# A change to a kernel

A Trainium2 kernel in raw Bass. Each change is traced through the code before it is run; then its result is given, and at the end why.

## The inputs

From the reference program:

~~~python
D_MODEL = 1024
BATCH = 1
SEQ = 256
DEPTH = 1
FOURIER_GROUPS = 4
FOURIER_GROUP_DIM = 128
D_FOURIER = FOURIER_GROUPS * FOURIER_GROUP_DIM
D_CONV = D_MODEL
CONV_WIDTH = 3
N_BRANCHES = 2
D_IN_PROJ = D_FOURIER + 3 * D_CONV + N_BRANCHES * D_MODEL
N_EXPERTS = 16
EC_CAPACITY = 2
D_EXPERT = 2048
N_MOD = 6
RMS_EPS = 1e-6
PLE_DIM = 256
EPS = 1e-6
LRU_WIDTH = 1024
LRU_BLOCKS = 8
LRU_BLOCK = LRU_WIDTH // LRU_BLOCKS
LRU_CONV = 4
LRU_C = 8.0
N_HEADS = 8
HEAD_DIM = 128
N_KV_HEADS = 2
GROUP = N_HEADS // N_KV_HEADS
ATTN_WIDTH = N_HEADS * HEAD_DIM
KV_WIDTH = N_KV_HEADS * HEAD_DIM
IDX_HEADS = 8
IDX_DIM = 64
TOPK_MAX = 256
Q_BLOCK = 128
N_BUCKETS = 32
MAX_DISTANCE = 128
D_FF = 3072
FFN_CONV = 3
IN_SPLITS = (LRU_WIDTH, LRU_WIDTH, ATTN_WIDTH, KV_WIDTH, KV_WIDTH,
             IDX_HEADS * IDX_DIM, IDX_DIM, IDX_HEADS, D_MODEL, D_MODEL)
IN_WIDTH = sum(IN_SPLITS)
DEPTH_3 = 2
N_MIXERS = 3
HEAD_DIM_3 = 64
N_HEADS_3 = D_MODEL // HEAD_DIM_3
D_FF_3 = 2816
def setup_inputs(seed=0):
    out = dict(first_inputs(seed))
    for name, value in second_inputs(seed + 1).items():
        if name != "x":
            out[name + "_2"] = value
    for name, value in third_inputs(seed + 2).items():
        if name != "x":
            out[name + "_3"] = value
    return out
def setup_inputs(seed=0):
    import zlib
    import numpy as np
    out = dict(_drawn_inputs(seed))
    spreads = {}
    factors = {'g_norm_mix': 3.415,
     'b_gate': 7.129,
     'g_norm_moe': 4.852,
     'b_router': 8.0,
     'lru_conv_b_2': 3.728,
     'lru_ba_2': 8.0,
     'lru_bx_2': 8.0,
     'q_norm_2': 7.429,
     'k_norm_2': 7.9,
     'ffn_conv_b_2': 8.0,
     'ple_norm_2': 6.779,
     'ffn1_norm_3': 8.0,
     'mix_norm_3': 8.0,
     'ffn2_norm_3': 8.0,
     'nsa_ck_pe_3': 8.0,
     'swa_sinks_3': 166.33,
     'final_norm_3': 186.408,
     'nsa_cv_pe_3': 8.0}
    for name, (base, spread) in spreads.items():
        noise = np.random.default_rng([zlib.crc32(name.encode()), seed]).standard_normal(out[name].shape)
        drawn = base * np.exp(spread * noise) if base else spread * noise
        out[name] = jnp.asarray(drawn.astype(out[name].dtype))
    for name, factor in factors.items():
        out[name] = (out[name] * factor).astype(out[name].dtype)
    return out
~~~

## The kernel

This version passes the check below. Parts that the changes do not touch are left out, as marked.

~~~python
from contextlib import ExitStack
import numpy as np
import concourse.bass as bass
from concourse import mybir
T, D = 256, 1024
P = 128
TT, DC = T // P, D // P
EPS = 1e-6
NEG = -1e30
# ... lines 10 to 15 stand in the diff
    tok = np.arange(T)
    parts = {}
# ... lines 18 to 21 left out
    cs = np.concatenate([np.cos(ang), -np.sin(ang)], 1) * norm
# ... lines 23 to 57 left out
    at, where, cols = 0, {}, []
# ... lines 59 to 79 left out
    at, where, rows = 0, {}, []
# ... lines 81 to 90 left out
        self.batch0, self.work0, self.slab0, self.kinds, self.times = {}, {}, {}, {}, {}
        self.slab0_body = {}
        self.batches = self.works = self.slabs = 0
        self.slab_end = []
    def add(self, name, kinds, frees=(), times=1, split=0):
# ... lines 96 to 99 left out
        self.batch0[name], self.work0[name], self.slab0[name] = self.batches, self.works, self.slabs
        self.kinds[name], self.times[name] = kinds, times
# ... lines 102 to 107 left out
    def done(self, name, i):
        return self.batch0[name] + i + 1
# ... lines 110 to 115 left out
def make_plan():
# ... lines 117 to 127 left out
    p.add("fourier_out", "WWWW", [3], split=1)
    p.add("mod9a", "W", [0])
# ... lines 130 to 148 stand in the diff
    p.add("q", "WWWW", [1, 3])
    p.add("lru_ri", "W" * 8, [7])
# ... lines 151 to 196 left out
def network(nc, dram, out, const_at, col_at, row_at):
# ... lines 198 to 201 left out
    plan = make_plan()
    ctx = ExitStack()
    def sb(name, shape):
        return ctx.enter_context(nc.sbuf_tensor(name, shape, fp32))
    twins = {}
    def twinned(name, shape):
        with nc.sbuf_tensor(name, shape, fp32) as plain:
            pass
        twins[name] = ctx.enter_context(nc.sbuf_tensor(f"{name}_r", shape, fp32r))
        return plain
    def sem(name):
        return ctx.enter_context(nc.semaphore(name))
# ... lines 214 to 216 left out
    ring = [twinned(f"ring{i}", [P, SLAB]) for i in range(NSLOT)]
    consts = sb("consts", [P, n_const])
    cols = sb("cols", [P, n_col])
    rows = sb("rows", [P, n_row])
    x = sb("x", [P, TT, D])
    xn = twinned("xn", [P, TT, D])
    hT = twinned("hT", [P, DC, T])
    AB, AC = twinned("AB", [P, 4096]), twinned("AC", [P, 4096])
    A = [twinned(f"A{i}", [P, 2048]) for i in range(9) if i not in (1, 2)]
    A[1:1] = [AC[:, 0:2048], AC[:, 2048:4096]]
    w_router = sb("w_router_sb", [P, DC, NE])
# ... lines 228 to 233 left out
    ones = sb("ones", [P, P])
    ones_mean = sb("ones_mean", [P, P])
    zeros = ctx.enter_context(nc.sbuf_tensor("zeros", [P, 512], bf16))
# ... lines 237 to 241 left out
    tmp = [sb(f"tmp{i}", [P, 512]) for i in range(4)]
    small = sb("small", [P, 640])
    c_pad = tmp[2][:, 0:256].rearrange("p (k m) -> p k m", m=32)
    def const(name, shape=None, **k):
        at, n = const_at[name]
        v = consts[:, at:at + n]
        return v.rearrange(shape, **k) if shape else v
    def col(name, i=0, n=1):
        return cols[:, col_at[name][0] + i:col_at[name][0] + i + n]
    def row(name):
        at, n = row_at[name]
        return rows[:, at:at + n]
    small_at = [0]
    def narrow(n):
        small_at[0] += n
        assert small_at[0] <= 640
        return small[:, small_at[0] - n:small_at[0]]
    ident = const("ident")
# ... lines 260 to 263 left out
    ss, ms, rstd = narrow(2), narrow(2), narrow(2)
# ... lines 265 to 267 left out
    modc = narrow(48)
    g_mix, g_moe = narrow(8), narrow(8)
    uf = A[0][:, 0:1024].rearrange("p (t n) -> p t n", t=TT)
    dft_v = A[1][:, :].rearrange("p (g n) -> p g n", g=4)
    f_v, f_b, f_cv, f_ga, f_gb, f_bc, f_z = (fm(A[i]) for i in (2, 3, 4, 5, 6, 1, 4))
    logit = narrow(32).rearrange("p (t e) -> p t e", t=TT)
    prob = narrow(32).rearrange("p (t e) -> p t e", t=TT)
    rmax, rsum = narrow(2), narrow(2)
    probT = tmp[0][0:NE, 0:T]
    probW = tmp[1][0:NE, 0:T]
    mask = tmp[2][0:NE, 0:T]
# ... lines 279 to 291 stand in the diff
    sq2 = fm(A[6])
    k2 = A[5][:, 0:512].rearrange("p (g t) -> p g t", g=2)
# ... lines 294 to 317 left out
    z_high, z_low = h_high, fm(twins["A4"])
    o_high, o_low = twins["hT"], fm(twins["A8"])
    def halves(name, s):
        pieces = split_areas(name, s)
        if len(pieces) == 1:
            at, area = pieces[0]
            n = area.shape[1] // 2
            pieces = [(at, area[:, 0:n]), (at + n, area[:, n:2 * n])]
        return pieces
    def split_areas(name, s):
# ... lines 328 to 334 stand in the diff
        if name in ("nsa_out", "swa_out"):
            a, b = (("A3", "A4"), ("A5", "A6"))[s]
# ... lines 337 to 379 left out
    bank = [ctx.enter_context(nc.psum_tensor(f"bank{i}", [P, 512], fp32)) for i in range(8)]
    acc = [[bank[0], bank[1]], [bank[2], bank[3]]]
# ... lines 382 to 387 stand in the diff
    fills_done = sem("fills_done")
    own = {"dve": sem("dve_own")}
    def filled(eng, name, i, it=0):
        eng.wait_ge(products_done, plan.done(name, i) + it * len(plan.kinds[name]))
    def loaded(eng, name, s, it=0):
        n = plan.slab0[name] + s
        per_pass = plan.slab0_body[name] // NSLOT * 32 if plan.times[name] > 1 else 0
        eng.wait_ge(slab_loaded[n % NSLOT], 32 * (n // NSLOT + 1) + it * per_pass)
        return ring[n % NSLOT]
    def split_number(name, s, it=0):
        return plan.split0[name] + s + 1 + it * plan.split_body[name]
    def work_bank(name, i):
        return bank[4 + plan.work(name, i) % 4]
    def copied(eng, name, i, it=0):
        w = plan.work(name, i)
        eng.wait_ge(bank_copied[w % 4], w // 4 + 1 + it * (plan.kinds[name].count("W") // 4))
    def frees(ins, name, i):
        return ins.then_inc(bank_copied[plan.work(name, i) % 4], 1)
    class Chain:
        def __init__(self, eng, which):
            self.eng, self.sem, self.n, self.off = eng, own[which], 0, 0
        def __call__(self, ins):
            ins.then_inc(self.sem, 1)
            self.n += 1
            self.eng.wait_ge(self.sem, self.n + self.off)
    def wide(a, dim, n):
        shape = list(a.shape)
        assert shape[dim] == 1
        shape[dim] = n
# ... lines 417 to 423 stand in the diff
             "low_ready", "high_norm", "h0_split", "y_high", "o_high", "hid_split", "cmp_x_ready", "cmp_in",
             "cmp_exp", "cmp_ready", "max3_ready", "exp3_done", "masks16_ready", "p3_ready", "out_ready",
             "out_stored", "low_norm", "r_diag", "r_summed", "r_row_ready", "rope_table")
    S = {n: sem(n) for n in names}
    NORMS = ["norm0", "norm1", "g_final", "norm2", "norm3", "norm4", "ffnorm0", "nsa_norm", "ffnorm1",
             "ffnorm2", "swa_norm", "ffnorm3", "final"]
# ... lines 430 to 436 stand in the diff
    block = ctx.enter_context(nc.Block())
    @block.sync
    def _(sp):
        def k_rows(w, c0, n):
            return w[:, c0:c0 + n].rearrange("(k p) n -> p k n", p=P)
        def two_halves(slot, src, n):
            dst = ring[slot][:, 0:8 * n].rearrange("p (k n) -> p k n", k=8)
            return [(dst[:, 4 * a:4 * a + 4, :], src[:, 4 * a:4 * a + 4, :]) for a in range(2)]
        def row_block(slot, w, r0, n):
            dst = ring[slot][:, 0:n * D].rearrange("p (k n) -> p k n", k=n)
# ... lines 447 to 449 left out
        def row_block_at(slot, w, r0, n):
            dst = ring[slot][:, 0:n * D].rearrange("p (k n) -> p k n", k=n)
            src = w[bass.ds(r0, n * P), :].rearrange("(k p) n -> p k n", p=P)
            h = n // 2
            return [(dst[:, 0:h, :], src[:, 0:h, :]), (dst[:, h:n, :], src[:, h:n, :])]
        def gate_up(slot, w, f0, width):
            dst = ring[slot][:, :].rearrange("p (k n) -> p k n", k=8)
            gate = w[:, bass.ds(f0, 256)].rearrange("(k p) n -> p k n", p=P)
            up = w[:, bass.ds(f0 + width, 256)].rearrange("(k p) n -> p k n", p=P)
# ... lines 459 to 464 stand in the diff
                sp.dma_start(dst, src).then_inc(slab_loaded[n % NSLOT], 16)
        def slot(name, s):
            return (plan.slab0[name] + s) % NSLOT
        def dense(name, w, n_slabs, c0=0):
            for s in range(n_slabs):
                load(name, s, two_halves(slot(name, s), k_rows(w, c0 + 512 * s, 512), 512))
        def loop(name, slab):
            body = plan.slab0_body[name]
            for s in range(body):
                load(name, s, slab(s, 0))
            with sp.Fori(1, plan.times[name]) as it:
                for s in range(body):
                    n = plan.slab0[name] + body + s
                    load(name, s, slab(s, it), after=plan.slab_end[n - NSLOT] + (it - 1) * len(plan.kinds[name]))
        def modulation(m):
            load(f"mod{m}a", 0, two_halves(slot(f"mod{m}a", 0), k_rows(dram("w_ada"), 512 * m, 512), 512))
# ... lines 481 to 488 left out
        load("fourier_out", 0, row_block(slot("fourier_out", 0), dram("w_fourier"), 0, 4))
# ... lines 490 to 507 stand in the diff
        dense("q", w_in2, 2, 2048)
        sl = slot("lru_ri", 0)
# ... lines 510 to 520 left out
            def slab(s, it):
                if s < 2:
                    return gate_up(slot(name, s), w_up, it * 512 + f0 + s * 256, width)
                return row_block_at(slot(name, s), w_down, it * 512 + f0, 4)
# ... lines 525 to 549 left out
        sl = slot("cmp_hid", 0)
# ... lines 551 to 565 left out
    def _(pe):
        mm = nc.tensor.matmul
        def open_bank(name, i, it=0):
            w = plan.work(name, i)
            if w >= 4:
                pe.wait_ge(bank_copied[w % 4], w // 4 + it * (plan.kinds[name].count("W") // 4))
            return bank[4 + w % 4]
        def slab(name, s, it=0):
            return loaded(pe, name, s, it)
        def split_slab(name, s, it=0):
# ... lines 576 to 582 left out
        def mm3(out_, lhs, rhs, start, stop):
            mm(out_, lhs[0], rhs[0], start=start, stop=False, skip_group_check=True)
            mm(out_, lhs[0], rhs[1], start=False, stop=False, skip_group_check=True)
            return mm(out_, lhs[1], rhs[0], start=False, stop=stop, skip_group_check=True)
        def h_parts(k, at=0, n=T):
            return h_high[:, k, at:at + n], h_low[:, k, at:at + n]
        def batch(ins):
            ins.then_inc(products_done, 1)
        def all_copied(name, idx):
            for i in idx:
                copied(pe, name, i)
        def normT(k, name):
            pe.wait_ge(S["xn_ready"], TT * k)
            for g in range(4):
                b = open_bank(name, g)
                for c in range(2):
                    for t in range(TT):
                        dst = b[:, c * T + t * P:c * T + (t + 1) * P]
                        chunk = slice((2 * g + c) * P, (2 * g + c + 1) * P)
                        if name == "norm1":
                            last = nc.tensor.transpose(dst, xn[:, t, chunk], ident)
# ... lines 604 to 612 stand in the diff
                        for c in range(2):
# ... lines 614 to 630 left out
        def feature_major(name, b0, s, src, n_k, n_f=4, stride=512, c0=0):
# ... lines 632 to 650 left out
        def token_major3(name, i, w, c0=256, n=256, stride=512):
            b = open_bank(name, i)
            for t in range(TT):
                for k in range(DC):
# ... lines 655 to 666 stand in the diff
            w = slab(name, s)
# ... lines 668 to 672 left out
        def clear_acc():
            for t in range(TT):
                for h in range(2):
                    mm(acc[t][h][:, :], zeros[:, 0:P], zeros[:, :], start=True, stop=False, skip_group_check=True)
        pe.wait_ge(fills_done, N_FILLS)
        pe.wait_ge(S["c_pad_ready"], 1)
        def modulation(m):
            w = slab(f"mod{m}a", 0)
            b = open_bank(f"mod{m}a", 0)
            for k in range(DC):
                j = 32 * (k % 4)
                last = mm(b[j:j + 32, :], c_pad[:, k, :], w[:, 512 * k:512 * k + 512], start=(k < 4),
                          stop=(k >= 4), tile_position=(0, j), skip_group_check=True)
            batch(last)
# ... lines 687 to 722 left out
        pe.wait_ge(inputs_loaded, N_INPUTS)
# ... lines 724 to 730 left out
        for s in range(2):
            feature_major3("conv_out", 2 * s, s, lambda k: (bc_high[:, k, :], bc_low[:, k, :]))
# ... lines 733 to 751 stand in the diff
            last = nc.tensor.transpose(b[0:NE, t * P:(t + 1) * P], prob[:, t, :], ident)
# ... lines 753 to 759 left out
        b = open_bank("slots", 0)
# ... lines 761 to 826 stand in the diff
            feature_major("lru_x", 2 * s, s, hT, DC)
        for s in range(2):
# ... lines 829 to 917 left out
        def gate_up_tile(name, i, w, j, it=0, parts=h_parts):
# ... lines 919 to 1164 left out
    def _(act):
        run = nc.scalar.activation
        def copy_out(name, i, dst, n=512, scale=1.0, rows_=P, it=0):
            filled(act, name, i, it)
            frees(run(dst, work_bank(name, i)[0:rows_, 0:n], ACT.Copy, scale=scale), name, i)
# ... lines 1170 to 1176 stand in the diff
                p = TT * h + t
                act.wait_ge(S["x_new"], x_parts(k, p + 1))
                run(acc[t][h][:, :], x[:, t, 512 * h:512 * h + 512], ACT.Square, scale=D ** -0.5,
                    accum_out=ss4[:, p:p + 1]).then_inc(S["squares_done"], 1)
# ... lines 1181 to 1194 left out
        def high(name, s, it=0):
            j = split_number(name, s) - 1
            if plan.times[name] == 1 and j >= 2 and not name.startswith("ffn"):
                act.wait_ge(products_done, plan.split_end[j - 2])
            w = loaded(act, name, s, it)
            for at, area in halves(name, s):
                run(area[:, :], w[:, at:at + area.shape[1]], ACT.Copy).then_inc(S["high_ready"], 1)
        def norm_out(name, gain, shift=None):
# ... lines 1203 to 1218 left out
        def modulation(m):
            copy_out(f"mod{m}a", 0, mod_part[:, :])
# ... lines 1221 to 1246 left out
        act.wait_ge(inputs_loaded, N_INPUTS)
        for s in range(10):
# ... lines 1249 to 1252 left out
            for half in range(2):
                if s < 4:
                    at = 4 * (s % 2) + 2 * half
                    dst = (f_v, f_b)[s // 2][:, at:at + 2, :]
                    copy_out(f"in{s}", half, dst.rearrange("p g t -> p (g t)"))
                if s >= 6:
                    i = 2 * (s - 6) + half
                    dst = (f_ga, f_gb)[i // 4]
                    two(f"in{s}", half, lambda f, b: run(dst[:, 2 * (i % 4) + f, :], b, ACT.Sigmoid,
                                                         bias=col("b_gate", 2 * i + f)))
            if s % 2 == 0:
                modulation(4 + s // 2)
# ... lines 1265 to 1290 stand in the diff
        act.wait_ge(S["lam_exp_in"], 1)
        run(sp_a, sp_a, ACT.Exp).then_inc(S["lam_exp_out"], 1)
# ... lines 1293 to 1507 left out
    def _(pool):
# ... lines 1509 to 1512 left out
        for dst, v in fills:
            nc.gpsimd.memset(dst, v).then_inc(fills_done, 1)
# ... lines 1515 to 1517 left out
        for dst, src in first:
            pool.dma_start(dst, src).then_inc(first_loaded, 16)
# ... lines 1520 to 1527 left out
        for dst, src in loads:
            pool.dma_start(dst, src).then_inc(inputs_loaded, 16)
        pool.wait_ge(fills_done, N_FILLS)
        def rsqrt(k):
            pool.wait_ge(S["mean_ready"], k + 1)
# ... lines 1533 to 1548 stand in the diff
            copied(pool, "bias", h)
        pool.dma_start(skew.rearrange("(p n) -> p n", p=P), bias_row[:, :, :].rearrange("p h j -> p (h j)"))\
            .then_inc(S["rows_out"], 16)
        pool.wait_ge(S["rows_out"], 16)
# ... lines 1553 to 1559 stand in the diff
    @block.vector
    def _(dve):
# ... lines 1562 to 1572 stand in the diff
        def normalise(k, rows=False):
            mean(k)
            for t in range(TT):
                dst, src = (xn, x[:, t, :]) if rows else (diag, ident)
                v.tensor_scalar(dst[:, t, :], src, rstd[:, t:t + 1], None, ALU.mult).then_inc(S["xn_ready"], 1)
        def low(name, s, it=0):
            slot = (plan.slab0[name] + s) % NSLOT
            for half, (at, area) in enumerate(halves(name, s)):
                dve.wait_ge(S["high_ready"], 2 * split_number(name, s, it) - 1 + half)
                part = slice(at, at + area.shape[1])
                ins = v.tensor_tensor(twins[f"ring{slot}"][:, part], ring[slot][:, part], area[:, :].bitcast(fp32),
                                      ALU.subtract)
            ins.then_inc(S["low_ready"], 1)
# ... lines 1586 to 1611 left out
        def x_updated(ins):
            ins.then_inc(S["x_new"], 1)
# ... lines 1614 to 1637 left out
        for dst, src in ((ident16[:, :], ident), (masks16[:, :, :].rearrange("p a s -> p (a s)"), masks_in)):
# ... lines 1639 to 1666 left out
        for half in range(2):
# ... lines 1668 to 1693 left out
            frees(v.tensor_tensor(f_z[:, two, :].rearrange("p c t -> p (c t)"), work_bank("fourier_out", i)[:, :],
                                  f_ga[:, two, :].rearrange("p c t -> p (c t)"), ALU.mult), "fourier_out", i)
        low("conv_out", 1)
        for i in range(4):
            filled(dve, "conv_out", i)
# ... lines 1699 to 1705 stand in the diff
            copied(dve, "conv_out", i)
# ... lines 1707 to 1711 left out
            v.tensor_tensor(z_low[:, two, :].rearrange("p c t -> p (c t)"), z, zh.bitcast(fp32), ALU.subtract)\
# ... lines 1713 to 1722 stand in the diff
                        link(v.tensor_tensor(tmp[t][:, :], acc[t][h][:, :], gate[:, 512 * h:512 * h + 512], ALU.mult))
# ... lines 1724 to 1744 stand in the diff
        dve.wait_ge(S["exp_ready"], 1)
        link(v.reduce_sum(rsum, logit[:, :, :], AX.X))
# ... lines 1747 to 1752 stand in the diff
        src = probT
# ... lines 1754 to 1763 left out
        frees(v.scalar_tensor_tensor(slot_of[:, :, :].rearrange("p t e -> p (t e)"),
# ... lines 1765 to 1790 stand in the diff
            .then_inc(S["lam_exp_in"], 1)
# ... lines 1792 to 1805 left out
        v.memset(ki[:, :, :], 0.0).then_inc(S["zeroed"], 1)
# ... lines 1807 to 1809 left out
        ins.then_inc(S["rel_ready"], 1)
# ... lines 1811 to 2040 left out
        for half in range(2):
# ... lines 2042 to 2049 left out
        for i, (src, pe_) in enumerate(((kp, "nsa_ck_pe_3"), (vp, "nsa_cv_pe_3"))):
# ... lines 2051 to 2129 left out
        for half in range(2):
# ... lines 2131 to 2170 left out
            v.scalar_tensor_tensor(xn[:, t, :], x[:, t, :], rstd[:, t:t + 1], row("gate_m"), ALU.mult, ALU.mult)\
# ... lines 2172 to 2202 left out
~~~

## The check

Each version is built for the chip and then run in the instruction-level simulator with its race detector on. The run must end, and the outputs must be finite and agree with the reference within bounds. A version can fail by a data race, a semaphore race, a deadlock, NaN or inf, wrong values, a read of memory that it has not written, or a refusal by the build. The simulator fills memory that was never written with NaN and refuses most reads of bytes that still belong to an earlier tile.

## Change 1, to the kernel above

~~~diff
--- before.py
+++ after.py
@@ -10,6 +10,7 @@
 NE, CAP, DE = 16, 32, 2048
 F2, F3 = 3072, 2816
 NSLOT, SLAB = 3, 4096
+NCELL = 12
 NB, BL, BS = 15, 32, 16
 def shape_constants():
     i128 = np.arange(P)
@@ -130,19 +131,22 @@
     p.add("conv_out", "WWWW", [1, 3], split=2)
     p.add("mod9b", "W")
     p.add("mod10a", "W", [0])
-    p.add("w_o", "AA", [0, 1], split=2)
+    p.add("w_o0", "A", [0], split=1)
     p.add("mod10b", "W")
+    p.add("w_o1", "A", [0], split=1)
+    p.add("norm1a", "WW")
     p.add("mod11a", "W", [0])
+    p.add("norm1b", "WW")
+    p.add("router_bias", "W")
+    p.add("router", "WW")
     p.add("mod11b", "W")
-    p.add("norm1", "WWWW")
-    p.add("router", "W")
     p.add("probsT", "W")
     p.add("maskT", "W")
     p.add("slots", "W")
-    p.add("scatterT", "W" * 8)
-    p.add("gather", "W" * 8)
-    p.add("experts", "AAAW" + "AAAW" + "W" + "AAAW" + "A", [0, 1, 2, 3, 4, 5, 6, 7, 9, 10, 11, 12], times=NE)
-    p.add("experts_end", "A")
+    p.add("gather0", "WW")
+    cells = "A" * 7 + "W"
+    p.add("experts", cells + cells + "W" + "WW" + "WW" + cells + "A", times=NE - 1)
+    p.add("experts_last", cells + cells + "W" + "WW" + cells + "AA")
     p.add("norm2", "WWWW")
     p.add("lru_x", "WWWW", [1, 3])
     p.add("lru_gate", "WWWW", [1, 3])
@@ -279,13 +283,18 @@
     top8 = narrow(8)
     maskT = narrow(32).rearrange("p (t e) -> p t e", t=TT)
     slot_of = narrow(32).rearrange("p (t e) -> p t e", t=TT)
-    sel = A[0][:, 0:1024].rearrange("p (t e s) -> p t e s", t=TT, e=NE)
-    sel_prob = AB[:, :].rearrange("p (t e g s) -> p t e g s", t=TT, e=NE, g=4)
-    scat = AC[:, :].rearrange("p (e t) -> p e t", e=NE)
-    xeT = AB[:, :].rearrange("p (c s) -> p c s", c=DC)
+    xT = hT
+    w_scaled = tmp[2][:, 0:128].rearrange("p (k e) -> p k e", e=NE)
+    w_shifted = tmp[2][:, 128:256].rearrange("p (k e) -> p k e", e=NE)
+    bias_e = narrow(16)
+    cell = [A[1], A[2], A[5], A[6], A[0], ring[0][:, 0:2048], ring[0][:, 2048:4096], ring[1][:, 0:2048],
+            ring[1][:, 2048:4096], ring[2][:, 0:2048], ring[2][:, 2048:4096], A[7]]
     xe_now = A[3][:, 0:256].rearrange("p (c s) -> p c s", c=DC)
     scat_now = A[3][:, 256:512]
     e_act, e_h, e_hT, e_y = (A[3][:, 512:1024], A[3][:, 1024:1536], A[3][:, 1536:2048], A[4][:, 0:512])
+    sel = A[4][:, 512:576].rearrange("p (t s) -> p t s", t=TT)
+    sel_prob = A[4][:, 576:832].rearrange("p (t g s) -> p t g s", t=TT, g=4)
+    xe_part = A[4][:, 832:1088].rearrange("p (c s) -> p c s", c=DC)
     l_t, l_ua, l_a, l_i, l_tmp, l_g = (fm(A[i]) for i in (0, 1, 2, 3, 4, 8))
     sp8, nsp8, sp_a, sp_b = narrow(8), narrow(8), narrow(8), narrow(8)
     q2 = fm(A[7])
@@ -328,7 +337,7 @@
         t_ = {n: twins[n][:, :] for n in ("AB", "A3", "A4", "A5", "A6", "A8")}
         if name == "swa_kv":
             return [(0, t_["AB"][:, 0:2048])]
-        if name in ("uf", "fourier_out", "conv_out", "w_o") or name.startswith("in"):
+        if name in ("uf", "fourier_out", "conv_out", "w_o0", "w_o1") or name.startswith("in"):
             if (plan.split0[name] + s) % 2 == 0:
                 return [(0, t_["AB"])]
             return [(0, twins["xn"][:, :, :].rearrange("p t d -> p (t d)")), (2048, t_["A8"])]
@@ -382,6 +391,7 @@
     products_done = sem("products_done")
     bank_copied = [sem(f"bank_copied{i}") for i in range(4)]
     slab_loaded = [sem(f"slab_loaded{i}") for i in range(NSLOT)]
+    cell_loaded = [sem(f"cell_loaded{i}") for i in range(NCELL)]
     inputs_loaded = sem("inputs_loaded")
     cols_loaded = sem("cols_loaded")
     first_loaded = sem("first_loaded")
@@ -417,7 +427,7 @@
         return a.broadcast_to(shape)
     names = ("c_act_ready", "c_pad_ready", "mod_ready", "x_new", "squares_done", "mean_ready", "rstd_ready",
              "xn_ready", "conv_ready", "z_ready", "logit_ready", "exp_ready", "prob_ready", "mask_ready",
-             "zeroed", "msq_ready", "sel_prob_ready", "expert_staged", "rel_ready", "rows_out", "bias_in",
+             "zeroed", "msq_ready", "sel_ready", "sel_prob_ready", "xe_ready", "w_scaled", "slots_ready", "e_y_ready", "rel_ready", "rows_out", "bias_in",
              "lam_exp_in", "lam_exp_out", "sp_ready", "ua_ready", "tanh_done", "decay_done", "mult_in",
              "mult_out", "scan_done", "lru_ready", "rsq_ready", "qk_ready", "relu_used", "att_in", "att_exp",
              "att_ready", "merged_ready", "conv_in", "gelu_done", "rope_ready", "final_row_in", "high_ready",
@@ -430,7 +440,16 @@
     N_FIRST, N_INPUTS, N_FILLS = 16 * 3, 16 * 8, 5
     R_NORMS = [4, 6, 7, 8, 9, 10, 11]
     def x_parts(k, n):
-        return TT * (k - 1) + n if k <= 3 else 6 + 4 * (k - 4) + n
+        return {1: 0, 2: 4, 3: 8}[k] + n if k <= 3 else 10 + 4 * (k - 4) + n
+    def squares_upto(k):
+        return (2, 6, 8, 10)[k] if k <= 3 else 10 + 4 * (k - 3)
+    E_CELLS = list(range(16)) + list(range(21, 29))
+    L_CELLS = list(range(16)) + list(range(19, 27))
+    def cell_ready(eng, i, e):
+        eng.wait_ge(cell_loaded[i % NCELL], 32 * e + 16 * (i // NCELL + 1))
+        return cell[i % NCELL]
+    E_UP, E_SCAT, E_GATHER, E_HT, E_DOWN, E_OUT = 15, 16, 17, 19, 28, 29
+    L_HT, L_DOWN, L_OUT = 17, 26, 27
     def split_norm(k):
         return k - 4
     dft_seq = const("dft_seq", "p (t n) -> p t n", t=TT)
@@ -459,6 +478,8 @@
             return [(dst[:, :, 0:256], gate), (dst[:, :, 256:512], up)]
         def load(name, s, halves, it=0, after=None):
             n = plan.slab0[name] + s
+            if 0 <= n - plan.slab0["lru_x"] < NSLOT:
+                after = plan.batch0["experts_last"] + L_CELLS[12 + 6 + 2 * (n % NSLOT)] + 1
             if n >= NSLOT:
                 sp.wait_ge(products_done, (plan.slab_end[n - NSLOT] if after is None else after))
             for dst, src in halves:
@@ -490,18 +511,43 @@
         modulation(9)
         dense("conv_out", dram("w_conv_out"), 2)
         modulation(10)
-        dense("w_o", dram("w_o"), 2)
+        dense("w_o0", dram("w_o"), 1)
+        dense("w_o1", dram("w_o"), 1, 512)
         modulation(11)
         w_gate_e, w_up_e, w_down_e = dram("w_gate_e"), dram("w_up_e"), dram("w_down_e")
-        def expert_slab(s, e):
-            sl = slot("experts", s)
-            if s < 8:
-                w = w_gate_e if s < 4 else w_up_e
-                dst = ring[sl][:, :].rearrange("p (k n) -> p k n", k=2)
-                src = w[bass.ds(e * D + (s % 4) * 256, 256), :].rearrange("(k p) n -> p k n", p=P)
-                return [(dst[:, k:k + 1, :], src[:, k:k + 1, :]) for k in range(2)]
-            return row_block_at(sl, w_down_e, e * DE + (s % 4) * 512, 4)
-        loop("experts", expert_slab)
+        def expert_cell(i, e):
+            if i < 16:
+                w = w_gate_e if i < 8 else w_up_e
+                src = w[bass.ds(e * D + (i % 8) * P, P), :]
+                dst = cell[i % NCELL][:, :]
+            else:
+                src = w_down_e[bass.ds(e * DE + (i - 16) * 256, 256), :].rearrange("(k p) n -> p k n", p=P)
+                dst = cell[i % NCELL][:, :].rearrange("p (k n) -> p k n", k=2)
+            sp.dma_start(dst, src).then_inc(cell_loaded[i % NCELL], 16)
+        def cell_used(i, e):
+            if i >= NCELL:
+                return plan.batch0["experts"] + E_CELLS[i - NCELL] + 1 + e * len(plan.kinds["experts"])
+            return plan.batch0["experts"] + E_CELLS[i + NCELL] + 1 + (e - 1) * len(plan.kinds["experts"])
+        sp.wait_ge(S["z_ready"], 4)
+        for i in range(NCELL):
+            if i in (5, 7, 9):
+                s = (i - 5) // 2
+                last = max(n for n in range(plan.slab0["lru_x"]) if n % NSLOT == s)
+                sp.wait_ge(products_done, plan.slab_end[last])
+            if i == 11:
+                sp.wait_ge(products_done, plan.done("w_o1", 0))
+            expert_cell(i, 0)
+        for i in range(NCELL, 24):
+            sp.wait_ge(products_done, cell_used(i, 0))
+            expert_cell(i, 0)
+        with sp.Fori(1, NE - 1) as e:
+            for i in range(24):
+                sp.wait_ge(products_done, cell_used(i, e))
+                expert_cell(i, e)
+        last0 = plan.batch0["experts_last"]
+        for i in range(24):
+            sp.wait_ge(products_done, cell_used(i, NE - 1) if i < NCELL else last0 + L_CELLS[i - NCELL] + 1)
+            expert_cell(i, NE - 1)
         w_in2 = dram("w_in_2")
         dense("lru_x", w_in2, 2, 0)
         dense("lru_gate", w_in2, 2, 1024)
@@ -604,9 +650,9 @@
                         else:
                             last = mm(dst, x[:, t, chunk], diag[:, t, :], start=True, stop=True)
                 batch(last)
-        def raw_normT(k, name):
-            for h in range(2):
-                banks = [open_bank(name, 2 * h + g) for g in range(2)]
+        def raw_normT(k, name, halves_=(0, 1), at=0):
+            for h in halves_:
+                banks = [open_bank(name, 2 * h + g - at) for g in range(2)]
                 for t in range(TT):
                     pe.wait_ge(S["x_new"], x_parts(k, 2 * h + t + 1))
                     for g in range(2):
@@ -655,12 +701,12 @@
                     last = mm3(b[:, t * n:(t + 1) * n], h_parts(k, t * P, P), w(k * stride + c0, n),
                                k == 0, k == DC - 1)
             batch(last)
-        def to_acc3(name, s, high, low):
+        def to_acc3(name, s, high, low, h=None):
             w = split_slab(name, s)
             for t in range(TT):
                 tile = slice(t * P, (t + 1) * P)
                 for k in range(DC):
-                    last = mm3(acc[t][s][:, :], (high[:, k, tile], low[:, k, tile]), w(512 * k, 512),
+                    last = mm3(acc[t][s if h is None else h][:, :], (high[:, k, tile], low[:, k, tile]), w(512 * k, 512),
                                k == 0, k == DC - 1)
             batch(last)
         def to_acc(name, s, src):
@@ -733,19 +779,28 @@
         modulation_sum(9)
         modulation(10)
         pe.wait_ge(S["z_ready"], 4)
-        for s in range(2):
-            to_acc3("w_o", s, z_high, z_low)
+        to_acc3("w_o0", 0, z_high, z_low, 0)
         modulation_sum(10)
+        to_acc3("w_o1", 0, z_high, z_low, 1)
+        raw_normT(1, "norm1a", (0,))
         modulation(11)
+        raw_normT(1, "norm1b", (1,), 2)
+        pe.wait_ge(inputs_loaded, N_INPUTS)
+        pe.wait_ge(S["w_scaled"], 2)
+        b = open_bank("router_bias", 0)
+        for k in range(DC):
+            last = mm(b[:, 0:NE], ones[:, :], w_shifted[:, k, :], start=(k == 0), stop=(k == DC - 1))
+        batch(last)
+        banks = [open_bank("router", t) for t in range(TT)]
+        for half in range(2):
+            all_copied("norm1a" if half == 0 else "norm1b", range(2))
+            for t in range(TT):
+                for k in range(4 * half, 4 * half + 4):
+                    last = mm(banks[t][:, 0:NE], xT[:, k, t * P:(t + 1) * P], w_scaled[:, k, :],
+                              start=(k == 0), stop=(k == DC - 1))
+                if half:
+                    batch(last)
         modulation_sum(11)
-        normT(2, "norm1")
-        all_copied("norm1", range(4))
-        b = open_bank("router", 0)
-        for t in range(TT):
-            for k in range(DC):
-                last = mm(b[:, t * NE:(t + 1) * NE], hT[:, k, t * P:(t + 1) * P], w_router[:, k, :],
-                          start=(k == 0), stop=(k == DC - 1))
-        batch(last)
         pe.wait_ge(S["prob_ready"], 1)
         b = open_bank("probsT", 0)
         for t in range(TT):
@@ -761,66 +816,72 @@
         mm(b[:, 0:NE], const("tri"), maskT[:, 0, :], start=True, stop=True)
         mm(b[:, NE:2 * NE], ones[:, :], maskT[:, 0, :], start=True, stop=False)
         batch(mm(b[:, NE:2 * NE], const("tri"), maskT[:, 1, :], start=False, stop=True))
-        pe.wait_ge(S["sel_prob_ready"], TT)
-        for i in range(8):
-            b = open_bank("scatterT", i)
-            for j in range(2):
+        pe.wait_ge(S["squares_done"], squares_upto(1))
+        clear_acc()
+        def gather(name, i, n):
+            pe.wait_ge(S["sel_ready"], n)
+            for half in range(2):
+                b = open_bank(name, i + half, n - 1 if name == "gather0" else n - 2)
+                for c in range(4):
+                    for t in range(TT):
+                        last = mm(b[:, c * CAP:(c + 1) * CAP], x[:, t, (4 * half + c) * P:(4 * half + c + 1) * P],
+                                  sel[:, t, :], start=(t == 0), stop=(t == 1))
+                batch(last)
+        def expert(name, e, it, i_hT, i_down, last_one):
+            for part in range(2):
+                b = open_bank(name, 8 * part + 7, it)
+                if part == 0:
+                    pe.wait_ge(S["xe_ready"], e + 1)
+                for k in range(DC):
+                    w = cell_ready(pe, 8 * part + k, e)
+                    for j in range(4):
+                        last = mm(b[32 * j:32 * j + 32, :], xe_now[:, k, :], w[:, 512 * j:512 * j + 512],
+                                  start=(k == 0), stop=(k == DC - 1), tile_position=(0, 32 * j),
+                                  skip_group_check=True)
+                    batch(last)
+            pe.wait_ge(S["sel_prob_ready"], e + 1)
+            b = open_bank(name, E_SCAT, it)
+            for t in range(TT):
+                last = nc.tensor.transpose(b[:, t * P:(t + 1) * P],
+                                           sel_prob[:, t, :, :].rearrange("p g s -> p (g s)"), ident)
+            batch(last)
+            if not last_one:
+                gather(name, E_GATHER, e + 2)
+            copied(pe, name, E_UP, it)
+            for half in range(2):
+                b = open_bank(name, i_hT + half, it)
+                for q in range(2):
+                    last = nc.tensor.transpose(b[:, q * P:(q + 1) * P],
+                                               e_h[:, (2 * half + q) * P:(2 * half + q + 1) * P], ident)
+                batch(last)
+            for half in range(2):
+                copied(pe, name, i_hT + half, it)
+            b = open_bank(name, i_down, it)
+            for m in range(4):
+                for hh in range(2):
+                    w = cell_ready(pe, 16 + 2 * m + hh, e)
+                    for qq in range(2):
+                        q = 2 * hh + qq
+                        for half in range(2):
+                            j = 32 * (2 * half + qq)
+                            last = mm(b[j:j + 32, :], e_hT[:, q * P + 32 * m:q * P + 32 * m + 32],
+                                      w[:, qq * D + 512 * half:qq * D + 512 * half + 512],
+                                      start=(m == 0 and hh == 0), stop=(m == 3 and hh == 1),
+                                      tile_position=(0, j), skip_group_check=True)
+                    batch(last)
+            copied(pe, name, i_down, it)
+            copied(pe, name, E_SCAT, it)
+            for half in range(2):
                 for t in range(TT):
-                    last = nc.tensor.transpose(b[:, j * T + t * P:j * T + (t + 1) * P],
-                                               sel_prob[:, t, 2 * i + j, :, :].rearrange("p g s -> p (g s)"), ident)
-            batch(last)
-        for c in range(DC):
-            b = open_bank("gather", c)
-            for t in range(TT):
-                last = mm(b[:, :], xn[:, t, c * P:(c + 1) * P], sel[:, t, :, :].rearrange("p e s -> p (e s)"),
-                          start=(t == 0), stop=(t == 1))
-            batch(last)
-        clear_acc()
-        with pe.Fori(0, NE) as e:
-            for part in range(2):
-                b = open_bank("experts", 4 * part + 3, e)
-                if part == 0:
-                    pe.wait_ge(S["expert_staged"], 2 * e + 1)
-                for m in range(4):
-                    w = slab("experts", 4 * part + m, e)
-                    for kk in range(2):
-                        k = 2 * m + kk
-                        for j in range(4):
-                            last = mm(b[32 * j:32 * j + 32, :], xe_now[:, k, :],
-                                      w[:, kk * DE + 512 * j:kk * DE + 512 * j + 512], start=(k == 0),
-                                      stop=(k == DC - 1), tile_position=(0, 32 * j), skip_group_check=True)
+                    last = mm(acc[t][half][:, :], scat_now[64 * half:64 * half + 64, t * P:(t + 1) * P],
+                              e_y[64 * half:64 * half + 64, :], start=False, stop=last_one,
+                              tile_position=(64 * half, 0), skip_group_check=True)
+                if last_one or half:
                     batch(last)
-            copied(pe, "experts", 7, e)
-            b = open_bank("experts", 8, e)
-            for q in range(4):
-                last = nc.tensor.transpose(b[:, q * P:(q + 1) * P], e_h[:, q * P:(q + 1) * P], ident)
-            batch(last)
-            copied(pe, "experts", 8, e)
-            b = open_bank("experts", 12, e)
-            for m in range(4):
-                w = slab("experts", 8 + m, e)
-                for q in range(4):
-                    for half in range(2):
-                        j = 32 * (2 * half + q % 2)
-                        last = mm(b[j:j + 32, :], e_hT[:, q * P + 32 * m:q * P + 32 * m + 32],
-                                  w[:, q * D + 512 * half:q * D + 512 * half + 512], start=(m == 0 and q < 2),
-                                  stop=(m == 3 and q >= 2), tile_position=(0, j), skip_group_check=True)
-                batch(last)
-            copied(pe, "experts", 12, e)
-            pe.wait_ge(S["expert_staged"], 2 * e + 2)
-            for t in range(TT):
-                for half in range(2):
-                    last = mm(acc[t][half][:, :], scat_now[64 * half:64 * half + 64, t * P:(t + 1) * P],
-                              e_y[64 * half:64 * half + 64, :], start=False, stop=False,
-                              tile_position=(64 * half, 0), skip_group_check=True)
-            batch(last)
-        def close_acc(name):
-            for t in range(TT):
-                for h in range(2):
-                    last = mm(acc[t][h][:, :], zeros[:, 0:P], zeros[:, :], start=False, stop=True,
-                              skip_group_check=True)
-            batch(last)
-        close_acc("experts_end")
+        gather("gather0", 0, 1)
+        with pe.Fori(0, NE - 1) as e:
+            expert("experts", e, e, E_HT, E_DOWN, False)
+        expert("experts_last", NE - 1, 0, L_HT, L_DOWN, True)
         normT(3, "norm2")
         all_copied("norm2", range(4))
         for s in range(2):
@@ -1170,7 +1231,7 @@
         def squares(k):
             for t in range(TT):
                 if k:
-                    act.wait_ge(S["x_new"], TT * (k - 1) + t + 1)
+                    act.wait_ge(S["x_new"], x_parts(k, 3 + t if k == 2 else 1 + t))
                 run(junk[:, t, :], x[:, t, :], ACT.Square, accum_out=ss[:, t:t + 1]).then_inc(S["squares_done"], 1)
         def part_squares(k, h):
             for t in range(TT):
@@ -1265,26 +1326,26 @@
         high("conv_out", 0)
         modulation(9)
         high("conv_out", 1)
-        high("w_o", 0)
-        high("w_o", 1)
+        high("w_o0", 0)
         modulation(10)
+        high("w_o1", 0)
+        part_squares(1, 0)
+        for g in range(2):
+            copy_out("norm1a", g, xT[:, 2 * g:2 * g + 2, :].rearrange("p c t -> p (c t)"))
         modulation(11)
-        act.wait_ge(S["mod_ready"], 2)
-        squares(1)
-        norm_out("norm1", g_moe, modc[:, 24:32])
+        part_squares(1, 1)
         act.wait_ge(S["logit_ready"], 1)
         run(logit[:, :, :], logit[:, :, :], ACT.Exp).then_inc(S["exp_ready"], 1)
-        for i in range(8):
-            copy_out("scatterT", i, scat[:, 2 * i:2 * i + 2, :].rearrange("p e t -> p (e t)"))
-        for c in range(DC):
-            filled(act, "gather", c)
-            frees(run(xeT[:, c, :], work_bank("gather", c)[:, :], ACT.Identity, scale=g_moe[:, c:c + 1],
-                      bias=modc[:, 24 + c:25 + c]), "gather", c)
-        with act.Fori(0, NE) as e:
-            filled(act, "experts", 3, e)
-            frees(run(e_act, work_bank("experts", 3)[:, :], ACT.Silu), "experts", 3)
-            copy_out("experts", 8, e_hT, it=e)
-            copy_out("experts", 12, e_y, it=e)
+        def expert(name, it, i_hT, i_down):
+            filled(act, name, 7, it)
+            frees(run(e_act, work_bank(name, 7)[:, :], ACT.Silu), name, 7)
+            copy_out(name, E_SCAT, scat_now, n=T, it=it)
+            for half in range(2):
+                copy_out(name, i_hT + half, e_hT[:, half * T:(half + 1) * T], n=T, it=it)
+            copy_out(name, i_down, e_y, it=it)
+        with act.Fori(0, NE - 1) as e:
+            expert("experts", e, E_HT, E_DOWN)
+        expert("experts_last", 0, L_HT, L_DOWN)
         squares(2)
         squares(3)
         norm_out("norm2", col("mix_norm_2", 0, 8))
@@ -1533,16 +1594,6 @@
             nc.gpsimd.tensor_tensor(out=rstd, in0=ms, in1=neg_half[:, 0:TT], op=ALU.pow).then_inc(S["rstd_ready"], 1)
         rsqrt(0)
         rsqrt(1)
-        for c in range(DC):
-            copied(pool, "gather", c)
-        for i in range(8):
-            copied(pool, "scatterT", i)
-        with pool.Fori(0, NE) as e:
-            body = len(plan.kinds["experts"])
-            pool.wait_ge(products_done, plan.done("experts", 7) - body + e * body)
-            nc.gpsimd.tensor_copy(xe_now[:, :, :], xeT[:, :, bass.ds(e * CAP, CAP)]).then_inc(S["expert_staged"], 1)
-            pool.wait_ge(products_done, plan.batch0["experts"] + e * body)
-            nc.gpsimd.tensor_copy(scat_now, AC[:, bass.ds(e * T, T)]).then_inc(S["expert_staged"], 1)
         rsqrt(2)
         rsqrt(3)
         for h in range(8):
@@ -1553,7 +1604,7 @@
         for t in range(TT):
             src = bass.AP(tensor=skew.tensor, offset=T - 1 - P * t, ap=[[8 * 512 - 1, P], [512, 8], [1, T]])
             pool.dma_start(bias2[:, t, :, :], src).then_inc(S["bias_in"], 16)
-        pool.wait_ge(S["x_new"], TT)
+        pool.wait_ge(S["x_new"], x_parts(1, 4))
         pool.dma_start(row("gate_m"), wide(dram("final_norm"), 0, P)).then_inc(S["final_row_in"], 16)
         for k in range(4, len(NORMS)):
             rsqrt(k)
@@ -1562,11 +1613,10 @@
         v = nc.vector
         link = Chain(dve, "dve")
         def mean(k):
-            if k <= 3:
-                dve.wait_ge(S["squares_done"], TT * (k + 1))
+            dve.wait_ge(S["squares_done"], squares_upto(k))
+            if k in (0, 2, 3):
                 v.tensor_scalar(ms, ss, 1.0 / D, EPS, ALU.mult, ALU.add).then_inc(S["mean_ready"], 1)
             else:
-                dve.wait_ge(S["squares_done"], 4 * TT + 4 * (k - 3))
                 v.scalar_tensor_tensor(ms, ss4[:, 0:2], EPS, ss4[:, 2:4], ALU.add, ALU.add)\
                     .then_inc(S["mean_ready"], 1)
             dve.wait_ge(S["rstd_ready"], k + 1)
@@ -1699,7 +1749,7 @@
             if i >= 2:
                 dve.wait_ge(S["z_ready"], i - 1)
             if i == 2:
-                low("w_o", 0)
+                low("w_o0", 0)
             two = slice(2 * i, 2 * i + 2)
             frees(v.tensor_tensor(tmp[i % 2][:, :], work_bank("conv_out", i)[:, :],
                                   f_gb[:, two, :].rearrange("p c t -> p (c t)"), ALU.mult), "conv_out", i)
@@ -1713,10 +1763,15 @@
                 .then_inc(S["z_ready"], 1)
         modulation(9)
         modulated_gain(g_moe, range(4, 10), 32, "g_norm_moe")
-        low("w_o", 1)
-        def add_acc(name, gate=None, scale=1.0, batches=(0, 1)):
+        low("w_o1", 0)
+        dve.wait_ge(S["mod_ready"], 2)
+        for dst, by in ((w_scaled, g_moe), (w_shifted, modc[:, 24:32])):
+            v.tensor_tensor(dst, w_router[:, :, :], wide(by.rearrange("p (k a) -> p k a", a=1), 2, NE), ALU.mult)\
+                .then_inc(S["w_scaled"], 1)
+        modulation(10)
+        def add_acc(names_, gate=None, scale=1.0, batches=(0, 1)):
             for h in range(2):
-                filled(dve, name, batches[h])
+                filled(dve, names_[h], batches[h])
                 for t in range(TT):
                     xs = x[:, t, 512 * h:512 * h + 512]
                     if gate is not None:
@@ -1724,21 +1779,23 @@
                         ins = v.tensor_tensor(xs, xs, tmp[t][:, :], ALU.add)
                     else:
                         ins = v.scalar_tensor_tensor(xs, acc[t][h][:, :], scale, xs, ALU.mult, ALU.add)
-                    if h == 1:
-                        x_updated(ins)
-                    elif gate is not None:
-                        link(ins)
-        add_acc("w_o", gate=row("gate_m"))
-        dve.wait_ge(S["x_new"], TT * 1)
-        normalise(1, rows=True)
-        modulation(10)
-        modulation(11)
-        filled(dve, "router", 0)
-        b = work_bank("router", 0)
-        for t in range(TT):
-            ins = v.tensor_tensor(logit[:, t, :], b[:, t * NE:(t + 1) * NE], row("b_router"), ALU.add)
-        frees(ins, "router", 0)
-        copied(dve, "router", 0)
+                    x_updated(ins)
+        add_acc(("w_o0", "w_o1"), gate=row("gate_m"), batches=(0, 0))
+        for g in range(2):
+            filled(dve, "norm1b", g)
+            frees(v.tensor_copy(xT[:, 4 + 2 * g:6 + 2 * g, :].rearrange("p c t -> p (c t)"),
+                                work_bank("norm1b", g)[:, :]), "norm1b", g)
+        filled(dve, "router_bias", 0)
+        frees(v.tensor_tensor(bias_e, work_bank("router_bias", 0)[:, 0:NE], row("b_router"), ALU.add),
+              "router_bias", 0)
+        copied(dve, "router_bias", 0)
+        mean(1)
+        for t in range(TT):
+            filled(dve, "router", t)
+            frees(v.scalar_tensor_tensor(logit[:, t, :], work_bank("router", t)[:, 0:NE], rstd[:, t:t + 1],
+                                         bias_e, ALU.mult, ALU.add), "router", t)
+        for t in range(TT):
+            copied(dve, "router", t)
         link(v.reduce_max(rmax, logit[:, :, :], AX.X))
         v.tensor_tensor(logit[:, :, :], logit[:, :, :], wide(rmax[:, :].rearrange("p (t a) -> p t a", a=1), 2, NE),
                         ALU.subtract).then_inc(S["logit_ready"], 1)
@@ -1747,6 +1804,7 @@
         link(v.reciprocal(rsum, rsum))
         v.tensor_tensor(prob[:, :, :], logit[:, :, :], wide(rsum[:, :].rearrange("p (t a) -> p t a", a=1), 2, NE),
                         ALU.mult).then_inc(S["prob_ready"], 1)
+        modulation(11)
         filled(dve, "probsT", 0)
         frees(v.tensor_copy(probT, work_bank("probsT", 0)[0:NE, 0:T]), "probsT", 0)
         copied(dve, "probsT", 0)
@@ -1765,26 +1823,50 @@
                                      work_bank("slots", 0)[:, 0:2 * NE], 1.0,
                                      maskT[:, :, :].rearrange("p t e -> p (t e)"), ALU.add, ALU.mult), "slots", 0)
         copied(dve, "slots", 0)
-        link(v.tensor_scalar(slot_of[:, :, :], slot_of[:, :, :], -1.0, None, ALU.add))
-        for t in range(TT):
-            link(v.tensor_tensor(sel[:, t, :, :], wide(const("iota", "p (a s) -> p a s", a=1), 1, NE),
-                                 wide(slot_of[:, t, :].rearrange("p (e a) -> p e a", a=1), 2, CAP), ALU.is_equal))
-        dve.wait_ge(S["prob_ready"], 1)
-        for t in range(TT):
-            for g in range(4):
-                ins = v.tensor_tensor(sel_prob[:, t, :, g, :], sel[:, t, :, :],
-                                      wide(prob[:, t, :].rearrange("p (e a) -> p e a", a=1), 2, CAP), ALU.mult)
+        v.tensor_scalar(slot_of[:, :, :], slot_of[:, :, :], -1.0, None, ALU.add).then_inc(S["slots_ready"], 1)
+        dve.wait_ge(S["slots_ready"], 1)
+        def select(e):
+            for t in range(TT):
+                ins = v.tensor_scalar(sel[:, t, :], const("iota"), slot_of[:, t, bass.ds(e, 1)], rstd[:, t:t + 1],
+                                      ALU.is_equal, ALU.mult)
+            ins.then_inc(S["sel_ready"], 1)
+        def weighted(e):
+            for t in range(TT):
+                ins = v.tensor_scalar(sel_prob[:, t, :, :], wide(const("iota", "p (a s) -> p a s", a=1), 1, 4),
+                                      slot_of[:, t, bass.ds(e, 1)], prob[:, t, bass.ds(e, 1)],
+                                      ALU.is_equal, ALU.mult)
             ins.then_inc(S["sel_prob_ready"], 1)
-        with dve.Fori(0, NE) as e:
-            filled(dve, "experts", 7, e)
-            copied(dve, "experts", 3, e)
-            frees(v.tensor_tensor(e_h, work_bank("experts", 7)[:, :], e_act, ALU.mult), "experts", 7)
-        add_acc("experts_end", gate=row("gate_f"), batches=(0, 0))
-        dve.wait_ge(S["x_new"], TT * 2)
+        def stage(name, i, it, n):
+            for half in range(2):
+                filled(dve, name, i + half, it)
+                cs = slice(4 * half, 4 * half + 4)
+                frees(v.tensor_tensor(xe_part[:, cs, :], work_bank(name, i + half)[:, 0:4 * CAP].rearrange(
+                    "p (c s) -> p c s", c=4), wide(g_moe[:, cs].rearrange("p (c a) -> p c a", a=1), 2, CAP), ALU.mult),
+                      name, i + half)
+            for half in range(2):
+                copied(dve, name, i + half, it)
+            v.tensor_tensor(xe_now[:, :, :], xe_part[:, :, :],
+                            wide(modc[:, 24:32].rearrange("p (c a) -> p c a", a=1), 2, CAP), ALU.add)\
+                .then_inc(S["xe_ready"], 1)
+        def product(name, it):
+            filled(dve, name, E_UP, it)
+            copied(dve, name, 7, it)
+            frees(v.tensor_tensor(e_h, work_bank(name, E_UP)[:, :], e_act, ALU.mult), name, E_UP)
+        select(0)
+        stage("gather0", 0, 0, 1)
+        with dve.Fori(0, NE - 1) as e:
+            weighted(e)
+            select(e + 1)
+            product("experts", e)
+            stage("experts", E_GATHER, e, e + 2)
+        weighted(NE - 1)
+        product("experts_last", 0)
+        add_acc(("experts_last", "experts_last"), gate=row("gate_f"), batches=(L_OUT, L_OUT + 1))
+        dve.wait_ge(S["x_new"], x_parts(2, 4))
         mean(2)
         x_updated(v.scalar_tensor_tensor(x[:, 0, :], x[:, 0, :], rstd[:, 0:1], row("g_final"), ALU.mult, ALU.mult))
         x_updated(v.scalar_tensor_tensor(x[:, 1, :], x[:, 1, :], rstd[:, 1:2], row("g_final"), ALU.mult, ALU.mult))
-        dve.wait_ge(S["x_new"], TT * 3)
+        dve.wait_ge(S["x_new"], x_parts(3, 2))
         lam = col("lru_lambda_2", 0, 8)
         link(v.tensor_scalar(sp_b, lam, -1.0, 0.0, ALU.mult, ALU.max))
         v.scalar_tensor_tensor(sp_a, sp_b, -2.0, lam, ALU.mult, ALU.subtract)\
~~~

### Trace

1. The hunks in order.
 - NCELL=12.
 - Plan: `w_o` splits into `w_o0`/`w_o1`. `norm1` becomes `norm1a`/`norm1b`. `router_bias`, a two-batch `router` and `gather0` are new. `experts` has 15 passes plus `experts_last`.
 - Areas: `xT`=hT; `w_scaled`, `w_shifted` in tmp[2]; `bias_e` (16 columns of small); 12 cells over A0, A1, A2, A5, A6, A7 and the ring; `sel`, `sel_prob`, `xe_part` in A4.
 - Split names; the `cell_loaded` semaphores; new names in S; `x_parts`, `squares_upto`, cell tables.
 - Sync: `lru_x` gating and cell loads.
 - PE: `raw_normT` and `to_acc3` arguments, the new router order, gather and expert.
 - ACT: squares waits, part squares, copies and the expert body.
 - Pool: staging removed, one x_new wait changed.
 - DVE: `mean`, `low` names, `w_scaled` writes, `add_acc`, router, `select`/`weighted`/`stage`/`product`.

2. Batch counts. `cells` is 7 A and a W. `experts` is 8+8+1+2+2+8+1 = 30 kinds. PE makes 8+8 up batches, 1 scatter, 2 gathers, 2 transposes, 8 down and 1 output batch (`if last_one or half` with one index per t loop): 30. Indices 7, 15, 16, 17, 19, 28, 29 match the constants. The last pass has 8+8+1+2+8+2 = 29, with outputs at 27 and 28, matching `L_OUT`. W per pass is 1+1+1+2+2+1 = 8, two per bank, so `count("W") // 4` = 2 is exact. Each W is freed once: 7, 16, 19, 20, 28 by ACT; 15, 17, 18 by DVE.

3. Counts on x_new. `add_acc` now increments on all four parts: 4 after w_o, 8 after the experts, 10 after `g_final`. `x_parts` gives bases 0, 4, 8, then 10. `squares(2)` waits 7 and 8, where each token tile's second half is done. squares_done is 2, 6, 8, 10, then 4 per norm, as `squares_upto` says. `clear_acc` waits 6, so ACT's Square writes into acc are finished. These agree.

4. Cells. Expert 0 fills cells 0 to 11. Cell i+12 waits for the batch of cell i, and expert e's cell i<12 waits for E_CELLS[i+12] of pass e-1. Reader waits are 32e+16 and, for i≥12, 32e+32. Two loads of one cell are never in flight together, because the second waits for the PE use that follows the first. For e=1, i=0: i=12 uses E_CELLS[12], value 12+1 in pass 0. For the last expert, i<12 uses pass 14 of `experts`, and i≥12 uses `experts_last`. Ring slot 0 holds cells 5 and 6, whose last uses are i=17 and 18; `L_CELLS[12 + 6 + 0]` is 18. Slots 1 and 2 give 20 and 22. This closes at those indices.

5. Expert staging. Could `select(e + 1)` overwrite sel under the gather for e? `stage` for e waited for both gather batches before that point. Could `weighted(e)` overwrite sel_prob? The transpose for e-1 precedes the gather that `stage` waited on. `xe_now` for e+1 is written after the gather of pass e, which PE issues after both up parts; PE matmuls complete in program order. `e_act` for e+1 needs xe_ready e+2, which DVE raises after `product`. `scat_now` and `e_y` are rewritten only after later PE batches. No overlap stays open.

6. PSUM around w_o. ACT's `part_squares(1, 0)` writes acc[t][0] after x_new 1 and 2, so after DVE's read. PE's w_o1 goes to acc[t][1], other banks. `xT` shares hT, but ACT's `copy_out("norm1a", ...)` waits for a batch issued after w_o1, so PE's earlier reads of hT are over. DVE `modulation(11)` moves after prob_ready, while PE's `modulation_sum(11)` precedes the prob wait, so no cycle appears there.

7. New names in tmp[2]: `w_scaled = tmp[2][:, 0:128]` and `w_shifted = tmp[2][:, 128:256]`. The unchanged line `c_pad = tmp[2][:, 0:256].rearrange("p (k m) -> p k m", m=32)` covers exactly the same 256 columns. c_pad is the stationary operand of every PE `modulation(m)`: `mm(b[j:j + 32, :], c_pad[:, k, :], w[...])`. Is the last modulation finished before DVE writes here?

8. DVE order: `low("w_o1", 0)`, wait mod_ready 2, the two `w_scaled` writes, `modulation(10)`, then `add_acc(("w_o0", "w_o1"), ...)`, which raises x_new. PE order: `modulation(10)`, w_o0, `modulation_sum(10)`, w_o1, `raw_normT(1, "norm1a", (0,))`, `modulation(11)`. PE's raw_normT waits for `S["x_new"]` 1 and 2. Those increments come from DVE instructions issued after the writes to tmp[2], and the VectorE queue is strict FIFO. So the matmuls of `modulation(11)` always read after c_pad has been replaced.

9. Modulation 10 against those writes: `low("w_o1")` waits for ACT's `high("w_o1", 0)`, which follows ACT's `modulation(10)` copy of mod10a. PE's modulation 10 reads are therefore over when DVE writes, and they saw the true c_pad. Only chunk 11 is hit. Both directions are ordered by semaphores, so this is no data race, and all bytes were written, so it is no unwritten read.

10. What chunk 11 then holds. For k=0 the stationary [P, 32] is `w_scaled` of chunks 0 and 1, not the conditioning vector with its padding; for k=4 to 7 it is `w_shifted`. The values are finite. Nothing printed rewrites c_pad: `c_pad_ready` is awaited once, at the start of PE. With N_MOD = 6 and 1024 columns each, columns 5632 to 6143 are the second half of the sixth modulation vector. The g_moe gain is built after `modulation(9)`, so chunks 10 and 11 supply what is left, `gate_f`. `add_acc(... gate=row("gate_f") ...)` multiplies the expert sum for columns 512 to 1023 by it, then x goes through a norm and all later layers. `modulation_sum` is left out, but it can only sum wrong partials.

11. Remaining places. `add_acc` drops the link on its h=0 add. The rewrite of tmp[0] at h=1 comes after the linked wait on tmp[1]'s write, which DVE issues behind the add that read tmp[0]; that closes. In `stage`, xe_part is read after `copied(dve, ...)` on both halves. `slot_of` is read after the slots_ready wait. `slot_of[:, t, bass.ds(e, 1)]` is a [P, 1] scalar at a register offset; the Trainium skill does not say that the builder refuses it. Small grows by 16 columns against an assert of 640, a total that cannot be formed here.

12. Weighing. The certain fault on every schedule is the overlay of `w_scaled`/`w_shifted` on c_pad before PE's `modulation(11)`. It is ordered and finite. No printed line shows a race or a cycle before it. The forecast is a run that ends with half of gate_f built from the router weights, and outputs outside the bounds.

Verdict before the run: it gives wrong values (chance of passing: 5 in 100).

### Result

The version deadlocked.

~~~text
DeadlockException: Deadlock detected!
simulate(): machine quiescent with 29 timeline(s) still parked — deadlock:
  core 0 I-10615: parked on SemWait { wait: SyncWait { sync_type: semaphore, id: 100, ant_name: Some("products_done"), wait_mode: sem_ge_imm, wait_value: Some(558), wait_reg: None }, receive_overhead_ns: 8 }
  core 0 I-11913: parked on SemWait { wait: SyncWait { sync_type: semaphore, id: 101, ant_name: Some("bank_copied0"), wait_mode: sem_ge_imm, wait_value: Some(59), wait_reg: None }, receive_overhead_ns: 8 }
  core 0 I-12353: parked on SemWait { wait: SyncWait { sync_type: semaphore, id: 151, ant_name: Some("lam_exp_out"), wait_mode: sem_ge_imm, wait_value: Some(1), wait_reg: None }, receive_overhead_ns: 7 }
[cut]
~~~

## Trying a fix

The cut message shows waits for `products_done` 558, `bank_copied0` 59 and `lam_exp_out` 1, likely ACT at `norm2`, Pool at `bias` and DVE. The PE line is cut. PE's `normT(3, "norm2")` waits for `xn_ready` at `TT * k` = 6. Each `normalise` gives 2, and `normT(2, "norm1")` used to wait for 4, so norm0 gave 2. The change removed `normalise(1, rows=True)`, so norm2's two make only 4. PE never writes `norm2`, so ACT never reaches `lam_exp_out`. A repair can restore norm1's two counts. Doing so on DVE also keeps any left-out wait that counts on from them; lowering one call's number would not. Step 10's overlay of `c_pad` would show next, so `w_scaled` and `w_shifted` need columns outside it.

~~~diff
--- before.py
+++ after.py
@@ -285,6 +285,6 @@
     slot_of = narrow(32).rearrange("p (t e) -> p t e", t=TT)
     xT = hT
-    w_scaled = tmp[2][:, 0:128].rearrange("p (k e) -> p k e", e=NE)
-    w_shifted = tmp[2][:, 128:256].rearrange("p (k e) -> p k e", e=NE)
+    w_scaled = tmp[2][:, 256:384].rearrange("p (k e) -> p k e", e=NE)
+    w_shifted = tmp[2][:, 384:512].rearrange("p (k e) -> p k e", e=NE)
     bias_e = narrow(16)
     cell = [A[1], A[2], A[5], A[6], A[0], ring[0][:, 0:2048], ring[0][:, 2048:4096], ring[1][:, 0:2048],
@@ -1797,10 +1797,12 @@
         for t in range(TT):
             copied(dve, "router", t)
-        link(v.reduce_max(rmax, logit[:, :, :], AX.X))
+        v.reduce_max(rmax, logit[:, :, :], AX.X).then_inc(S["xn_ready"], 1)
+        dve.wait_ge(S["xn_ready"], TT + 1)
         v.tensor_tensor(logit[:, :, :], logit[:, :, :], wide(rmax[:, :].rearrange("p (t a) -> p t a", a=1), 2, NE),
                         ALU.subtract).then_inc(S["logit_ready"], 1)
         dve.wait_ge(S["exp_ready"], 1)
         link(v.reduce_sum(rsum, logit[:, :, :], AX.X))
-        link(v.reciprocal(rsum, rsum))
+        v.reciprocal(rsum, rsum).then_inc(S["xn_ready"], 1)
+        dve.wait_ge(S["xn_ready"], TT * 2)
         v.tensor_tensor(prob[:, :, :], logit[:, :, :], wide(rsum[:, :].rearrange("p (t a) -> p t a", a=1), 2, NE),
                         ALU.mult).then_inc(S["prob_ready"], 1)
~~~

The max and the reciprocal each give `xn_ready` one count in place of a link, and DVE waits for 3 and then 4, so both results stay ordered before their readers. norm2 then brings 6. The router weights take columns 256 to 511 of `tmp[2]`, outside `c_pad`, and chunk 11 reads its true operand. Risks are a left-out use of those columns, a left-out absolute count on `x_new` or `squares_done`, and a race the deadlock hid. Chance of passing: 72 in 100.

The patched version passed the check.

The run confirms that the patched version passes; it was not run on a chip. The patch cures the missing counts. Each moved count replaces a link with an equal DVE wait, so it adds no order and gives up nothing of the change. `xn_ready` now also counts two results that are no norm. Lowering the wait of `normT(3, "norm2")` by two is the other place to mend, together with any left-out later wait that counts on from the lost pair. That norm0 and norm2 each bring two counts rests on `normalise` calls that are left out. Neither the counts nor the move off `c_pad` was run alone. The move changes no wait, so it is the counts that ended the deadlock; that the pass also needed the move was not tested.

## Why change 1 failed

A wait for a running count can end only if the increments that can come without that wait having passed add up to its threshold. The rule comes from the code; the Trainium skill's page on debugging hangs lists unsatisfiable semaphore waits as a cause of hangs, so a chip would hang too (not run). Before the change, `normalise(1, rows=True)` supplied the missing pair.

The trace in hindsight. No step visited `xn_ready`. Step 3 recounted `x_new` and `squares_done` only, and step 6 followed the replaced norm without asking what the removed `normalise(1, rows=True)` had signalled. Step 12's "No printed line shows a race or a cycle before it" looked only ahead of the overlay, and the wait that can never be met stands after it, at norm2; the forecast of "a run that ends" and the verdict of wrong values were false.

Steps 7 to 10 found a second fault that the code supports: `w_scaled` and `w_shifted` replace `c_pad` before `modulation(11)` reads it. The run deadlocked, so its effect on the outputs was not seen. The patched version does not have it, since both names now lie in columns 256 to 511 of `tmp[2]`. The batch, bank and `x_new` counts of steps 2 and 3 stand. Step 4 misread a table: 18, 20 and 22 are the indices into `L_CELLS`, and the entries there are 21, 23 and 25; the gating still names the right cells.

To carry over. When a change removes a producer that increments a counting semaphore, recount every later wait whose threshold is a running ordinal such as `TT * k`, including waits on lines the diff leaves alone.
